# A change to a kernel

A Trainium2 kernel in raw Bass. Each change is traced through the code before it is run; then its result is given, and at the end why.

## The inputs

From the reference program:

~~~python
D_MODEL = 1024
BATCH = 1
SEQ = 1024
DEPTH = 1
DEC_BATCH = 1
DEC_SEQ = 32
PAST_LEN = 1024
CHUNK = 64
HA = 8
DKA = 128
DVA = 128
CONV_W = 4
QK_A = HA * DKA
VA = HA * DVA
C_CONV = 2 * QK_A + VA
HB = 8
DHB = 64
WB = HB * DHB
BAND_CHUNKS = 8
BAND_PAST = BAND_CHUNKS * CHUNK
REL_MIN = -(CHUNK - 1)
REL_MAX = 128
N_REL = REL_MAX - REL_MIN + 1
O_Z = C_CONV
O_B = O_Z + VA
O_A = O_B + HA
O_QKV_B = O_A + HA
O_GATE = O_QKV_B + 3 * WB
N_IN = O_GATE + 2 * D_MODEL
N_GROUPS = 4
EXP_PER_GROUP = 4
N_EXPERTS = N_GROUPS * EXP_PER_GROUP
D_EXPERT = 256
TOP_K = 2
ALPHA = (2 * DEPTH) ** 0.25
BETA_INIT = (8 * DEPTH) ** -0.25
LN_EPS = 1e-5
RMS_EPS = 1e-6
kernel_name = 'hybrid_streaming_encoder_step'
~~~

The reference program's inputs, by name, type and shape:

~~~text
x_prompt: float32 [1, 1024, 1024]
x_sample: float32 [1, 32, 1024]
c_prompt: float32 [1, 1024]
c_sample: float32 [1, 1024]
state_conv_a: float32 [1, 1, 3, 3072]
state_gdn: float32 [1, 1, 8, 128, 128]
cache_k_b: float32 [1, 1, 512, 8, 64]
cache_v_b: float32 [1, 1, 512, 8, 64]
ln_in_g: float32 [1024]
ln_in_b: float32 [1024]
w_mod: float32 [1, 1024, 6144]
b_mod: float32 [1, 6144]
w_in: float32 [1, 1024, 7696]
conv_w: float32 [1, 4, 3072]
a_log: float32 [1, 8]
dt_bias: float32 [1, 8]
gdn_norm_w: float32 [1, 128]
rel_bias: float32 [1, 8, 192]
w_up_a: float32 [1, 1024, 1024]
w_up_b: float32 [1, 512, 1024]
w_out: float32 [1, 1024, 1024]
ln1_g: float32 [1, 1024]
ln1_b: float32 [1, 1024]
w_rg: float32 [1, 1024, 4]
b_rg: float32 [1, 4]
w_re: float32 [1, 1024, 16]
b_re: float32 [1, 16]
w_gate_e: float32 [1, 16, 1024, 256]
w_up_e: float32 [1, 16, 1024, 256]
w_down_e: float32 [1, 16, 256, 1024]
ln2_g: float32 [1, 1024]
ln2_b: float32 [1, 1024]
~~~

## The kernel

This version passes the check below. Parts that the changes do not touch are left out, as marked.

~~~python
from contextlib import ExitStack
import numpy as np
import concourse.bass as bass
from concourse import mybir
F32 = mybir.dt.float32
F32R = mybir.dt.float32r
ALU = mybir.AluOpType
ACT = mybir.ActivationFunctionType
AX = mybir.AxisListType
P = 128
D = 1024
KD = D // P
PR = 1024
SR = 32
ROWS = PR + SR
TILES = PR // P + 1
PAD = TILES * P
NJ = 3
NW = ROWS // NJ
PIN = PR - 2 * NW
HA = 8
CH = 64
# ... lines 23 to 29 left out
PAIRS = HB // 2
BAND = 512
KT = BAND // P + 1
# ... lines 33 to 37 left out
MAXCH = 32
TCH = MAXCH + 4
RING = 4
TAB_E, TAB_S, TAB_END, TAB_N = 0, TCH, 2 * TCH, 2 * TCH + NE
# ... lines 42 to 68 left out
        self.nc, self.ctx, self.d = nc, ctx, dram
# ... lines 70 to 86 left out
def sb(nc, ctx, name, shape, dtype=F32):
    return ctx.enter_context(nc.sbuf_tensor(name, shape, dtype))
def plain(ap):
    return ap.bitcast(F32)
def split_matmul(pe, out, lhsT, rhs, start, stop):
    (lh, ll), (rh, rl) = lhsT, rhs
    pe.matmul(out, lh, rh, start=start, stop=False)
    pe.matmul(out, lh, rl, start=False, stop=False)
    return pe.matmul(out, ll, rh, start=False, stop=stop)
# ... lines 96 to 101 left out
def phase_entry(nc, c):
    d = c.d
    COLS = 512
# ... lines 105 to 107 left out
    TAB, FIRST, W = d["table"].shape[1], P - CH, KT * P
# ... lines 109 to 111 left out
    with ExitStack() as ctx:
# ... lines 113 to 118 left out
        mod = [sb(nc, ctx, f"mod{i}", [P, COLS]) for i in range(2)]
# ... lines 120 to 141 left out
        stat_done, std_done, xn, turned, xT_in, hx_done, sx_done, last_done, hi_done, hi_v, lo_done = (
            c.sem("n_" + n) for n in ("stat", "std", "xn", "turned", "xTin", "hx", "sx", "last", "hi", "hiv", "lo"))
# ... lines 144 to 146 left out
        with nc.Block() as block:
            @block.sync
            def _(sp):
# ... lines 150 to 177 left out
                for lo, hi in ((C_ID + 1, C_M16), (C_M16 + 1, NCONST)):
                    sp.dma_start(c.consts[:, lo:hi, :], d["consts"][:, lo:hi, :]).then_inc(rest_in, 16)
                sp.wait_ge(tab_out, 16)
                for h in range(HB):
                    row = d["table"][h, 0:W]
                    sp.dma_start(d["toeplitz"][h], bass.AP(row.tensor, row.offset, [[1, P], [1, W]])).then_inc(c.toep, 16)
                sp.wait_ge(rest_in, 32)
            @block.scalar
            def _(act):
# ... lines 187 to 198 left out
                def weights(w):
                    act.wait_ge(g_raw, 16 * (w + 1))
                    act.activation(c.w2[w][0][:, :, :], c.wraw[:, :, :], ACT.Copy).then_inc(g_high, 1)
                def modulation(q):
# ... lines 203 to 205 left out
                    act.activation(mod[q % 2][:, :], psm[:, :], ACT.Copy).then_inc(m_taken, 1)
# ... lines 207 to 242 left out
                for n in range(NJ):
                    act.wait_ge(b_ready, n + 1)
                    act.activation(rT[:, n * NW:(n + 1) * NW], pb[n], ACT.Copy).then_inc(b_taken, 1)
# ... lines 246 to 337 left out
            def _(dve):
# ... lines 339 to 379 left out
                def weights(w):
                    dve.wait_ge(g_high, w + 1)
                    hi, lo = c.w2[w]
                    dve.tensor_tensor(lo[:, :, :], c.wraw[:, :, :], plain(hi[:, :, :]), ALU.subtract).then_inc(g_split, 1)
                def low(k):
# ... lines 385 to 388 left out
                    hi, lo = (m[:, k, :] for m in c.hT)
                    dve.tensor_tensor(lo, xT[:, k, :], plain(hi), ALU.subtract).then_inc(lo_done, 1)
                dve.wait_ge(tab_in, 16)
                end = FIRST + NREL
                for lo, hi, src in ((0, FIRST, tab[:, 0:1].to_broadcast([HB, FIRST])), (FIRST, end, tab[:, :]),
                                    (end, TAB, tab[:, NREL - 1:NREL].to_broadcast([HB, TAB - end]))):
                    dve.tensor_scalar(tab8[:, lo:hi], src, INV, None, ALU.mult).then_inc(tab_made, 1)
# ... lines 396 to 433 left out
def phase_deltanet(nc, c):
# ... lines 435 to 444 left out
    QB, KB, VB, ZB = range(4)
# ... lines 446 to 466 left out
    def slot_steps(h, n):
        per = 4 if h == HA - 1 else 6 if h in (-1, HA - 2) else 8
        total = start(h + 1) - start(h)
        lo, hi = (min(per * i, 3 * i + 6 if h == HA - 1 else total, total) for i in (n, n + 1))
# ... lines 471 to 480 left out
    use, count = {}, [0] * NGRP
# ... lines 482 to 491 left out
    with ExitStack() as ctx:
# ... lines 493 to 495 left out
        wraw, w2 = c.wraw, c.w2
# ... lines 497 to 521 left out
        S = [buf(f"S{i}", [P, P]) for i in range(2)]
# ... lines 523 to 531 left out
        bank = [c.banks[:, i, :] for i in range(8)]
        pj, stg, ob, sw = (bank[0], bank[6]), bank[1:4], bank[4:6], bank[7]
# ... lines 534 to 570 left out
        with nc.Block() as block:
            @block.sync
            def _(sp):
                for dst, src in ((cw, d["conv_w"]), (cst, d["conv_state"])):
                    sp.dma_start(dst[:, :, :, :], src).then_inc(s["small"], 16)
# ... lines 576 to 594 left out
                for h in range(-1, HA):
# ... lines 596 to 608 left out
                    if h == HA - 1:
                        sp.wait_ge(s["pj_taken"], 2 + NJ * (jobs.index((h, VB)) + 1))
# ... lines 611 to 616 left out
                    sp.dma_start(d["ya"][h], yat[:, 0:ROWS]).then_inc(c.ya_out, 16)
# ... lines 618 to 620 left out
            def _(act):
                def high(w):
# ... lines 623 to 625 left out
                    if w > 2:
                        act.wait_ge(s["pj_ready"], NJ * (w - 2))
                    act.activation(w2[w % 2][0][:, :, :], wraw[:, :, :], ACT.Copy).then_inc(s["w_high"], 1)
                def take(i):
                    (h, b), j = jobs[i // NJ], i % NJ
                    if i >= NJ:
                        act.wait_ge(s["pj_ready"], i + 1 - NJ)
# ... lines 633 to 637 left out
                    else:
# ... lines 639 to 642 left out
                        elif j < 2:
                            x = act.activation(raw[b][:, CW - 1 + j * NW:CW - 1 + (j + 1) * NW], src[:, 0:NW], ACT.Copy)
                        else:
                            act.activation(raw[b][:, SOFF - CW + 1:SOFF], cst[:, h, b, :], ACT.Copy)
                            act.activation(raw[b][:, SOFF:SOFF + SR], src[:, PIN:NW], ACT.Copy)
                            act.activation(c.tail[:, h, b, 0:3], src[:, PIN - 3:PIN], ACT.Copy)
                            act.activation(c.tail[:, h, b, 3:6], src[:, NW - 3:NW], ACT.Copy)
                            x = act.activation(raw[b][:, CW - 1 + 2 * NW:CW - 1 + PR], src[:, 0:PIN], ACT.Copy)
                    x.then_inc(s["pj_taken"], 1)
                    if j == NJ - 1:
                        high(i // NJ + 2)
                def tap(a, b):
                    act.wait_ge(s["pj_taken"], 2 + NJ * (jobs.index((a, b)) + 1))
                    if a > 0:
                        last = "T_V" if b == VB else "QK"
                        act.wait_ge(full[NGRP - 1], use[a - 1, last, NGRP - 1] + 1)
# ... lines 659 to 662 left out
                def silu(a, b):
                    act.wait_ge(s[f"conv{b}"], a + 1)
                    act.activation(f[b][:, 0:PR], f[b][:, 0:PR], ACT.Silu)
                    act.activation(f[b][:, PR:ROWS], f[b][:, SCONV:SCONV + SR], ACT.Silu).then_inc(s["actv"], 1)
# ... lines 667 to 669 left out
                def prep(a):
                    if a > 0:
                        tap(a, QB)
                    yield
                    silu(a, KB)
                    yield
                    act.wait_ge(s["dm_min"], a + 1)
                    act.activation(Dm[:, :], Dm[:, :], ACT.Exp).then_inc(s["dm"], 1)
                    yield
# ... lines 679 to 685 left out
                    yield
                    silu(a, QB)
                    square(a)
                    yield
# ... lines 690 to 693 left out
                    yield
                    yield
# ... lines 696 to 698 left out
                    yield
# ... lines 700 to 708 left out
                def evacuate_upper(a, stage, dst):
                    up = HALVES[0]
                    for g in range(NGRP):
                        src = take_from(act, a, stage, g)
                        act.activation(dst(g), src[up, 0:G3 * HB2].rearrange("p (t n) -> p t n", n=HB2),
# ... lines 714 to 783 left out
            def _(pool):
                def low(w):
# ... lines 786 to 788 left out
                    hi, lo = w2[w % 2]
                    pool.tensor_tensor(lo[:, :, :], wraw[:, :, :], plain(hi[:, :, :]), ALU.subtract).then_inc(s["w_split"], 1)
# ... lines 791 to 810 left out
            def _(pe):
                def products(ws):
                    for w in ws:
                        if w >= EARLY:
                            weights_split(pe, w)
                        for j in range(NJ):
                            i = NJ * w + j
                            pe.wait_ge(s["pj_taken"], NJ + 1 if i == NJ + 1 else i + 1)
                            for k in range(KD):
                                mm = split_matmul(pe, pj[i % 2][:, 0:NW], [m[:, k, :] for m in w2[w % 2]],
                                                  c.h(k, j * NW, (j + 1) * NW), start=(k == 0), stop=(k == KD - 1))
                                if k == KD - 1:
                                    mm.then_inc(s["pj_ready"], 1)
                                yield
# ... lines 825 to 861 left out
                def prep(a):
                    yield
                    yield
                    pe.wait_ge(s["actv"], 3 * a + 1)
                    stage(a, "KK", mul(f[KB], f[KB]))
                    yield
                    yield
                    yield
                    norms(a)
                    yield
                    stage(a, "T_K", turn(f[KB]))
                    yield
# ... lines 874 to 964 left out
            def _(dve):
# ... lines 966 to 988 left out
                def low(w):
                    dve.wait_ge(s["w_high"], w - EARLY + 1)
                    hi, lo = w2[w % 2]
                    dve.tensor_tensor(lo[:, :, :], wraw[:, :, :], plain(hi[:, :, :]), ALU.subtract).then_inc(s["w_split_v"], 1)
# ... lines 993 to 997 left out
                def prep(a):
# ... lines 999 to 1001 left out
                    yield
                    tap(a, KB, 3)
                    yield
# ... lines 1005 to 1009 left out
                    yield
                    tap(a, QB, 1)
                    yield
                    tap(a, QB, 2)
                    tap(a, QB, 3)
                    yield
                    low(first_job[a - 1] + 1)
                    yield
# ... lines 1018 to 1021 left out
                    yield
# ... lines 1023 to 1027 left out
                    yield
# ... lines 1029 to 1038 left out
                    yield
# ... lines 1040 to 1042 left out
                    yield
# ... lines 1044 to 1053 left out
                    yield
                    for j in range(5, 8):
                        eliminate(j)
                    yield
# ... lines 1058 to 1062 left out
                    yield
# ... lines 1064 to 1066 left out
                    yield
# ... lines 1068 to 1071 left out
                    yield
# ... lines 1073 to 1075 left out
                    yield
                    tap(a, VB, 2)
                    tap(a, VB, 3)
                def combine(a, stage, dst, other, op):
                    for g in range(NGRP):
                        src = take_from(dve, a, stage, g)
                        dve.tensor_tensor(grp(dst, g), src[:, 0:W3], grp(other, g), op).then_inc(free[g], 1)
                def rows_scaled(a, g):
                    return c1[:, G3 * g:G3 * g + G3].unsqueeze(2).to_broadcast([P, G3, HB2])
                def plus_rt(a, stage, dst):
                    for g in range(NGRP):
                        src = take_from(dve, a, stage, g)
                        dve.tensor_tensor(dst(g), src[:, 0:G3 * HB2], hgrp(RT, g), ALU.add).then_inc(free[g], 1)
# ... lines 1089 to 1132 left out
                def output(h, name):
# ... lines 1134 to 1142 left out
                    if name == "T_O":
                        if h > 0:
                            dve.wait_ge(c.ya_out, 16 * h)
                        dve.wait_ge(s["pj_taken"], 2 + NJ * (jobs.index((h, ZB)) + 1))
                        for g in range(NGRP):
                            src = take_from(dve, h, "T_O", g)
                            lo, hi = g * W3, min((g + 1) * W3, ROWS)
                            dve.scalar_tensor_tensor(out=yat[:, lo:hi], in0=src[:, 0:hi - lo], scalar=nw[:, 0:1],
                                                     in1=zs[:, lo:hi], op0=ALU.mult, op1=ALU.mult).then_inc(free[g], 1)
# ... lines 1152 to 1188 left out
                for i, sem in enumerate((s["pj_taken"], s["o_taken"])):
                    dve.memset(ssq[:, 1, i:i + 1], 0.0).then_inc(sem, 2)
                for b in range(3):
                    st.mark(dve.memset(raw[b][:, 0:CW - 1], 0.0))
                    st.mark(dve.memset(f[b][:, ROWS:PAD], 0.0))
# ... lines 1194 to 1210 left out
                            dve.tensor_copy(S[1][:, :], sw[:, P:2 * P]).then_inc(s["S"], 1)
# ... lines 1212 to 1237 left out
def phase_attention(nc, c):
    d = c.d
    W = KT * P
    NKS = BAND + SR
    SCALE = float(DHB) ** -0.5
    ORDER = (2, 0, 1)
    FILL = 2
    with ExitStack() as ctx:
        def buf(name, shape, dtype=F32):
            return sb(nc, ctx, name, shape, dtype)
        yb = [buf(f"yb{i}", [P, ROWS]) for i in range(2)]
        w = [buf(f"wa{i}", [P, KD, P]) for i in range(2)] + [c.wraw]
        w2 = [c.w2[1 - c.ahead], [buf(f"wa1_{n}", [P, KD, P], F32R) for n in ("high", "low")], c.w2[c.ahead]]
        qT = [c.raw[0], buf("qT1", [P, PAD])]
        kT = [c.raw[1], buf("kT1", [P, ROWS])]
        vT = c.raw[2]
        v = [buf(f"v{i}", [P, TILES, P]) for i in range(2)]
        kc, vc = buf("kc", [P, BAND]), buf("vc", [P, BAND // P, P])
        bias, brev = buf("bias", [P, 2, W]), buf("brev", [P, 2, W])
        x = [buf(f"sx{i}", [P, W]) for i in range(2)]
        pr = [[buf(f"pr{i}{j}", [P, W]) for j in range(2)] for i in range(2)]
        pt = [buf(f"pt{i}", [P, W]) for i in range(2)]
        waits, warm = buf("waits", [P, 1]), buf("exp_warm", [P, 1])
# ... lines 1261 to 1279 stand in the diff
        wm_in = [c.sem(f"a_wm{i}") for i in range(RM)]
        xt, l0 = spare[0:2], spare[2:4]
        x_in, x0_out = ([c.sem(f"a_{n}{i}") for i in range(2)] for n in ("xin", "x0out"))
        l0_in, x_centred, x_made = (c.sem("a_" + n) for n in ("l0", "xcentred", "xmade"))
        STEPS = {1: 2, 2: 1, 3: 2, 4: 1, 5: 2, 6: 1, 7: 2, 8: 1, 9: 2, 10: 2}
        def keys(t):
            if t == TILES - 1:
                return 0, KT, NKS
            first = max(0, t - KT + 1)
            return first, t - first + 1, (t - first + 1) * P
        def bcol(t):
            return 0 if t == TILES - 1 else (KT - keys(t)[1]) * P
        def unit(p, t, e):
            return 2 * (TILES * p + t) + e + 1
# ... lines 1294 to 1297 left out
        def job(p, o, j):
            return 3 * NJ * (p - 1) + NJ * o + j + 1
        with nc.Block() as block:
            @block.sync
            def _(sp):
# ... lines 1303 to 1314 left out
                def cache(p):
                    if p > 0:
                        sp.wait_ge(s["y_ready"], tile(p - 1, TILES - 1))
                    sp.dma_start(kc[:, :], d["k_cache"][p]).then_inc(s["k_in"], 16)
                    sp.dma_start(vc[:, :, :], d["v_cache"][p]).then_inc(s["v_in"], 16)
                def outputs(p):
                    if p > 0:
                        sp.wait_ge(s["pj_taken"], job(p, 2, NJ - 1))
                    sp.wait_ge(s["vt_taken"], NJ * p + NJ)
                    i = p % 2
                    sp.dma_start(d["kb_p"][p], kT[i][:, PR - BAND:PR]).then_inc(s["kv_out"], 16)
                    sp.dma_start(d["kb_s"][p], kT[i][:, PR:ROWS]).then_inc(s["kv_out"], 16)
                    nt = (PR - BAND) // P
# ... lines 1328 to 1341 left out
                def gate_rows(folded):
                    out = d["gate_rows"].rearrange("(g s k) c -> g s (k c)", g=4, s=2)
                    sp.wait_ge(s["part"] if folded else s["m_taken"], 3 if folded else 4)
                    for g, sec in enumerate(ROW_SECTIONS):
                        if (g in (1, 2)) == folded:
                            for n in (2 * sec, 2 * sec + 1):
                                m, lo = n // 4, n % 4 * 32
                                sp.dma_start(out[g][:, n % 2 * 512:n % 2 * 512 + 512], mod[lo:lo + 2, m - 1, :]).then_inc(s["rows_out"], 16)
# ... lines 1350 to 1355 left out
                for j in range(4):
                    sp.dma_start(mod[32 * j:32 * j + 2, :, :], rows[j, 1:3].unsqueeze(0).to_broadcast([2, 2, 512])).then_inc(s["bm_in"], 16)
                for p in range(PAIRS):
                    if p == PAIRS - 1:
                        sp.wait_ge(s["sc_ready"], tile(p - 1, TILES - 1))
# ... lines 1361 to 1395 left out
            def _(act):
                def high(p, o):
# ... lines 1398 to 1401 left out
                    if p > 1:
                        act.wait_ge(s["pj_ready"], job(p - 1, o, NJ - 1))
                    act.activation(w2[b][0][:, :, :], w[b][:, :, :], ACT.Copy).then_inc(s["w_high"], 1)
                def take(p, o, j):
                    act.wait_ge(s["pj_ready"], job(p, o, j))
                    dst = (qT[p % 2], kT[p % 2], vT)[ORDER[o]]
                    if ORDER[o] == 2:
                        act.wait_ge(s["vt_ready"], NJ * p)
                    if ORDER[o] == 0 and p >= 2:
                        act.wait_ge(s["sc_ready"], tile(p - 2, TILES - 1))
# ... lines 1412 to 1418 stand in the diff
                        act.wait_ge(s["y_ready"], tile(p - 2, TILES - 1))
                        act.wait_ge(s["kv_out"], 64 * (p - 1))
                    dst, src = v[p % 2], v_bank[p][j].rearrange("p (t n) -> p t n", n=P)
                    if j < NJ - 1:
                        a = act.activation(dst[:, NJ * j:NJ * j + NJ, :], src, ACT.Copy)
                    else:
                        act.activation(dst[0:SR, TILES - 1, :], src[0:SR, 2, :], ACT.Copy)
                        a = act.activation(dst[:, NJ * j:NJ * j + 2, :], src[:, 0:2, :], ACT.Copy)
                    a.then_inc(s["vt_taken"], 1)
                def soft(p, t, e):
                    nk = keys(t)[2]
                    act.wait_ge(s["x_ready"], unit(p, t, e))
                    if tile(p, t) > 2:
                        act.wait_ge(s["pt_ready"], unit(p, t, e) - 4)
                    act.activation(pr[tile(p, t) % 2][e][:, 0:nk], x[e][:, 0:nk], ACT.Exp, scale=SCALE, bias=num[:, e, 1:2],
                                   accum_out=num[:, e, 2:3]).then_inc(s["p_ready"], 1)
                def turned(p, t, e):
                    n = keys(t)[1]
                    act.wait_ge(s["pt_ready"], unit(p, t, e))
# ... lines 1438 to 1441 left out
                    else:
                        act.activation(pt[e][0:SR, BAND:W], pst[0:SR, BAND:W], ACT.Copy)
                        a = act.activation(pt[e][:, 0:BAND], pst[:, 0:BAND], ACT.Copy)
# ... lines 1445 to 1448 left out
                for p in range(PAIRS):
                    for i in range(TILES + 2):
                        if p == PAIRS - 1 and i in GATE_AT:
                            g = GATE_AT.index(i)
                            act.wait_ge(s["g_in"], 16 * g + 16)
                            act.wait_ge(s["pj_ready"], job(p, g, NJ - 1))
                            act.activation(c.w2[c.ahead ^ g][0][:, :, :], c.wraw[:, :, :], ACT.Copy).then_inc(s["g_high"], 1)
# ... lines 1456 to 1469 left out
                for n in range(NJ):
                    act.wait_ge(s["g_ready"], n + 1)
                    act.activation(c.first_gate[:, n * NW:(n + 1) * NW], gate_bank[n][:, 0:NW], ACT.Copy)
            @block.gpsimd
            def _(pool):
# ... lines 1475 to 1482 left out
                    pool.dma_start(m[:, :], row.partition_broadcast(P)).then_inc(l0_in, 16)
                load(0)
                for t in range(TILES):
                    if t + 1 < TILES:
                        load(t + 1)
                    pool.wait_ge(x_made, t + 1)
# ... lines 1489 to 1503 stand in the diff
                        yield
# ... lines 1505 to 1511 stand in the diff
                    if j > 0 and p > 0:
                        pe.wait_ge(s["vt_taken"], NJ * p + j)
                    for t in range(NJ * j, NJ * j + NJ):
                        r = rows_of(t)
                        tr = pe.transpose(v_bank[p][j][0:r, (t - NJ * j) * P:(t - NJ * j + 1) * P],
                                          vT[:, t * P:t * P + r], c.consts[:, C_ID, :])
                    tr.then_inc(s["vt_ready"], 1)
                def scores(p, t):
                    if t == 0 and p == 0:
                        pe.wait_ge(s["qz"], 1)
                    elif t == 0:
                        pe.wait_ge(s["pj_taken"], job(p, 2, NJ - 1))
                    if t > 0 or p > 0:
                        pe.wait_ge(s["x_ready"], unit(p, t, 0) - 1)
# ... lines 1526 to 1540 stand in the diff
                    pe.wait_ge(s["p_norm"], unit(p, t, e))
                    if unit(p, t, e) > 1:
                        pe.wait_ge(s["pt_taken"], unit(p, t, e) - 1)
                    else:
                        pe.wait_ge(s["vt_taken"], NJ)
                    for k in range(n):
                        m = SR if t == TILES - 1 and k == n - 1 else P
                        tr = pe.transpose(pst[0:m, k * P:(k + 1) * P], pr[tile(p, t) % 2][e][:, k * P:k * P + m], c.consts[:, C_ID, :])
                    tr.then_inc(s["pt_ready"], 1)
                def values(p, t, vjobs):
                    first, n, _ = keys(t)
                    pe.wait_ge(s["pt_taken"], unit(p, t, 1))
                    if t > 0 or p > 0:
                        pe.wait_ge(s["y_taken"], tile(p, t) - 1)
                    pe.wait_ge(s["vt_taken"], vjobs)
# ... lines 1556 to 1570 left out
                def modulation():
                    pe.wait_ge(s["pj_taken"], job(PAIRS - 1, 2, NJ - 1))
                    for i in range(MSTEPS):
                        k = i % KD
                        for half in range(2):
                            n = 2 * i + half
                            pe.wait_ge(wm_in[n % RM], 16 * (n // RM + 1))
# ... lines 1578 to 1591 stand in the diff
                            if k == KD - 1:
                                mm.then_inc(s["g_ready"], 1)
                            yield
                gate = gates()
                def gate_steps(count):
                    for _ in range(count):
                        next(gate, None)
                for p in range(PAIRS):
# ... lines 1600 to 1603 left out
                    for i in range(TILES + 2):
                        if i < TILES:
                            scores(p, i)
                        vjob = p + 1 < PAIRS and NJ <= i < 2 * NJ
                        if vjob:
                            pe.wait_ge(s["y_taken"], tile(p, i - 3))
                            turn_v(p + 1, i - NJ)
                        last = p == PAIRS - 1
                        step(0 if last else FILL)
                        if i >= 2:
                            values(p, i - 2, NJ * (p + 1) + (i - NJ + 1 if vjob else NJ if p + 1 < PAIRS and i >= 2 * NJ else 0))
# ... lines 1615 to 1625 stand in the diff
                        if last and i == TILES:
                            gate_steps(2)
                gate_steps(NJ * KD)
            @block.vector
            def _(dve):
                PER = 4 + 4 * TILES
                dve.memset(mod[:, :, :], 0.0).then_inc(s["bm_zero"], 1)
                dve.memset(qT[0][:, ROWS:PAD], 0.0)
                dve.memset(qT[1][:, ROWS:PAD], 0.0).then_inc(s["qz"], 1)
                def soft(st, p, t, e):
                    nk, b0 = keys(t)[2], bcol(t)
                    if unit(p, t, e) > 2:
                        dve.wait_ge(s["p_ready"], unit(p, t, e) - 2)
                    dve.wait_ge(s["sc_ready"], tile(p, t))
                    dve.memset(waits[:, :], 0.0)
                    st.link(dve.tensor_tensor_reduce(x[e][:, 0:nk], sc[e][:, 0:nk], bias[:, e, b0:b0 + nk],
                                                     1.0, -3.0e38, ALU.add, ALU.max, num[:, e, 0:1]))
                    dve.tensor_scalar(num[:, e, 1:2], num[:, e, 0:1], -SCALE, None, ALU.mult).then_inc(s["x_ready"], 1)
                def norm(st, p, t, e):
                    nk = keys(t)[2]
                    dve.wait_ge(s["p_ready"], unit(p, t, e))
                    st.link(dve.reciprocal(num[:, e, 3:4], num[:, e, 2:3]))
                    pn = pr[tile(p, t) % 2][e][:, 0:nk]
                    dve.tensor_scalar(pn, pn, num[:, e, 3:4], None, ALU.mult).then_inc(s["p_norm"], 1)
# ... lines 1650 to 1666 left out
                    dve.wait_ge(x_centred, t + 1)
                    dve.scalar_tensor_tensor(out=rows[0:r, :], in0=rows[0:r, :], scalar=c.rstd0[0:r, t:t + 1], in1=l0[1][0:r, :],
                                             op0=ALU.mult, op1=ALU.add).then_inc(x_made, 1)
                def take_mod(m):
                    if m == 0:
                        dve.wait_ge(s["bm_in"], 64)
# ... lines 1673 to 1679 stand in the diff
                    dve.wait_ge(s["l1_rows"], 64)
                    dve.wait_ge(s["m_taken"], 4)
                    dve.tensor_tensor(brev[64:P, 0, 0:512], offset, scale, ALU.mult).then_inc(s["part"], 1)
                    dve.wait_ge(s["part"], 1)
                    dve.tensor_tensor(shift, shift, brev[64:P, 0, 0:512], ALU.add).then_inc(s["part"], 1)
                    dve.tensor_tensor(scale, scale, gain, ALU.mult).then_inc(s["part"], 1)
                def low(p, o):
                    b = ORDER[o]
                    dve.wait_ge(s["w_high"], split(p, o))
                    if p > 1:
                        dve.wait_ge(s["pj_ready"], job(p - 1, o, NJ - 1))
                    dve.tensor_tensor(w2[b][1][:, :, :], w[b][:, :, :], plain(w2[b][0][:, :, :]),
                                      ALU.subtract).then_inc(s["w_split"], 1)
                st = Chain(dve, s["chain"])
                def turned_bias(p):
# ... lines 1695 to 1699 left out
                    for e in range(2):
                        st.mark(dve.memset(bias[CH:P, e, 0:CH], -1e30))
                        st.mark(dve.memset(bias[0:CH, e, W - CH:W], -1e30))
                    st.wait()
                turned_bias(0)
                for p in range(PAIRS):
                    for i in range(TILES + 2):
# ... lines 1707 to 1710 left out
                        if p == PAIRS - 1 and i in GATE_AT:
                            g = GATE_AT.index(i)
                            hi, lo = c.w2[c.ahead ^ g]
                            dve.wait_ge(s["g_high"], g + 1)
                            dve.wait_ge(s["pj_ready"], job(p, g, NJ - 1))
                            dve.tensor_tensor(lo[:, :, :], c.wraw[:, :, :], plain(hi[:, :, :]), ALU.subtract).then_inc(s["g_split"], 1)
# ... lines 1717 to 1734 left out
def phase_merge(nc, c):
# ... lines 1736 to 1743 left out
    with ExitStack() as ctx:
        raw = [c.wraw, sb(nc, ctx, "wx1", [P, KD, P])]
        w2 = [c.w2[c.ahead], c.w2[1 - c.ahead]]
        yraw = [sb(nc, ctx, f"y_raw{i}", [P, ROWS]) for i in range(RAW_Y)]
        yb2 = [nc.alloc_sbuf_tensor_at(f"yb_{n}", [P, PAIRS, ROWS], F32R, offset=c.wo_at + i * PAIRS * ROWS * 4)
               for i, n in enumerate(("high", "low"))]
        gate = [c.mixT, sb(nc, ctx, "gate_b", [P, KD, ROWS])]
        psg = [ctx.enter_context(nc.psum_tensor(f"pg{i}", [P, 512], F32)) for i in range(RG)]
        psu = [ctx.enter_context(nc.psum_tensor(f"pu{i}", [P, 512], F32)) for i in range(RU)]
# ... lines 1753 to 1764 left out
        def cols(n):
            return slice(n * NW, (n + 1) * NW)
# ... lines 1767 to 1773 left out
        with nc.Block() as block:
# ... lines 1775 to 1802 left out
            def _(pe):
                def product(j, lead, out, rhs):
                    for n in range(NJ):
                        for k in range(depth(j)):
                            if n == 0 and j > 1 and k in (0, depth(j) // 2):
                                pe.wait_ge(w_split, 2 * (j - 2) + 1 + k // (depth(j) // 2))
                            if n == 0 and j in lead:
                                pe.wait_ge(y_split, lead[j] + k + 1)
                            if k == 0:
                                yield n
                            mm = split_matmul(pe, out(n)[:, 0:NW], [m[:, k, :] for m in w2[j % 2]], rhs(k, n),
                                              start=(k == 0), stop=(k == depth(j) - 1))
                        yield mm
                for j in range(1, B0):
                    step = product(j, {}, lambda n: psg[(NJ * j + n) % RG], lambda k, n: c.h(k, n * NW, (n + 1) * NW))
# ... lines 1818 to 1821 left out
                for j in range(B0, JOBS):
                    ys = yb2 if j < A0 else c.hT
                    first = NJ * (j - B0)
                    step = product(j, {B0: 0, A0: PAIRS}, lambda n: psu[(first + n) % RU], lambda k, n: [m[:, k, cols(n)] for m in ys])
# ... lines 1826 to 1835 left out
            def _(act):
                def high(j):
                    free(act, j - 2)
                    for h in range(2):
                        act.wait_ge(w_in[j % 2][h], 16 * (j // 2))
                        act.activation(w2[j % 2][0][:, half(j, h), :], raw[j % 2][:, half(j, h), :], ACT.Copy).then_inc(w_high, 1)
                act.activation(gate[0][:, 0, :], c.first_gate[:, :], ACT.Sigmoid).then_inc(g_taken, NJ)
                for j in range(JOBS):
                    if 0 < j < B0:
                        for n in range(NJ):
                            act.wait_ge(g_ready, NJ * (j - 1) + n + 1)
                            act.activation(gate[j % 2][:, j // 2, cols(n)], psg[(NJ * j + n) % RG][:, 0:NW], ACT.Sigmoid).then_inc(g_taken, 1)
# ... lines 1848 to 1853 left out
            def _(dve):
                def low(j):
                    free(dve, j - 2)
                    hi, lo = w2[j % 2]
                    for h in range(2):
                        dve.wait_ge(w_high, 2 * (j - 2) + h + 1)
                        dve.tensor_tensor(lo[:, half(j, h), :], raw[j % 2][:, half(j, h), :], plain(hi[:, half(j, h), :]),
                                          ALU.subtract).then_inc(w_split, 1)
                for j in range(JOBS):
                    if j == B0:
                        dve.wait_ge(g_taken, NJ * B0)
                    if j >= B0:
                        q = 1 if j < A0 else 0
                        row = (j - B0) % KD
                        for n in range(NJ):
                            use, g = NJ * (j - B0) + n, gate[q][:, row, cols(n)]
                            dve.wait_ge(u_ready, use + 1)
                            dve.tensor_tensor(g, psu[use % RU][:, 0:NW], g, ALU.mult).then_inc(u_taken, 1)
# ... lines 1872 to 1876 left out
                    for i in y_after(j):
                        hi, lo = y_parts(i)
                        dve.wait_ge(y_high, i + 1)
                        dve.tensor_tensor(lo, yraw[i % RAW_Y][:, :], plain(hi), ALU.subtract).then_inc(y_split, 1)
                dve.wait_ge(mixed, NJ * KD)
def phase_residual(nc, c):
# ... lines 1883 to 1888 left out
    with ExitStack() as ctx:
# ... lines 1890 to 1906 left out
        psy = [ctx.enter_context(nc.psum_tensor(f"py{i}", [P, 1024], F32)) for i in range(2)]
        pst = ctx.enter_context(nc.psum_tensor("pt_x1", [P, KD, P], F32))
        psr = ctx.enter_context(nc.psum_tensor("p_rt", [P, 512], F32))
        psg = ctx.enter_context(nc.psum_tensor("p_g", [P, 512], F32))
# ... lines 1911 to 1921 left out
        with nc.Block() as block:
            @block.sync
            def _(sp):
# ... lines 1925 to 1940 left out
                for i in range(TILES + 1):
# ... lines 1942 to 1944 left out
                    if i >= 1:
                        u = i - 1
                        for ready, dst, src, out in ((h2_ready, d["h2"], h2, h_out), (x1_ready, d["x1"], x1, x_out)):
                            sp.wait_ge(ready, i)
                            sp.dma_start(dst[place(u), :], src[u % 2][0:rows_at(u), :]).then_inc(out[u % 2], 16)
# ... lines 1950 to 1953 left out
            def _(pe):
                def sample():
                    pe.wait_ge(c.wo_in, 16 * KD // 2)
                    for k in range(KD):
                        for q in range(4):
                            mm = pe.matmul(flat2(pst[:, :, :])[q * GRP:(q + 1) * GRP, 0:QW], c.mixT[:, k, PR:ROWS],
# ... lines 1960 to 1990 left out
                for i in range(1, TILES):
# ... lines 1992 to 1994 left out
                    def product(k, h):
                        return split_matmul(pe, psy[i % 2][:, h * 512:(h + 1) * 512], [m[:, k, :] for m in mix2[i % 2]],
                                            [w[:, k, h * 512:(h + 1) * 512] for w in wo2], start=(k == 0), stop=(k == KD - 1))
                    if i == 1:
                        for k in range(KD):
                            pe.wait_ge(wo_low, k + 1)
                            for h in range(2):
                                mm = product(k, h)
                        mm.then_inc(y_ready, 2)
                    else:
                        for h in range(2):
                            for k in range(KD):
                                mm = product(k, h)
# ... lines 2008 to 2156 left out
def dispatch(nc, c, psc, pso, pse):
# ... lines 2158 to 2232 left out
    def route(dve, tabled, routed):
# ... lines 2234 to 2277 left out
        for i, k in enumerate((1, 2, 4, 8)):
            dst = end[i % 2]
            st.mark(dve.tensor_copy(dst[:, 0:k], src[:, 0:k]))
            st.link(dve.tensor_tensor(dst[:, k:NE], src[:, k:NE], src[:, 0:NE - k], ALU.add))
            src = dst
# ... lines 2283 to 2310 left out
        for at in (TAB_E, TAB_S):
# ... lines 2312 to 2330 left out
def phase_experts(nc, c):
# ... lines 2332 to 2334 left out
    with ExitStack() as ctx:
# ... lines 2336 to 2400 left out
        with nc.Block() as block:
            @block.sync
            def _(sp):
# ... lines 2404 to 2420 left out
                with sp.Fori(1, NE // RING) as m:
                    for e in range(RING):
                        last = sp.value_load(c.table[0:1, bass.ds(RING * m + (e - RING + TAB_END), 1)], min_val=0, max_val=MAXCH)
                        sp.wait_ge(dn, last + 2)
# ... lines 2425 to 2432 left out
                for dst, src in ((c.lng2, d["ln2_g"]), (c.lnb2, d["ln2_b"])):
                    sp.dma_start(dst[:, :], src.partition_broadcast(P)).then_inc(c.ln_in, 16)
# ... lines 2435 to 2662 left out
    same, blk = r // P == col // P, r // 16 == col // 16
# ... lines 2664 to 2726 left out
def build(nc, d):
    with ExitStack() as ctx:
# ... lines 2729 to 2731 left out
        c.one = sb(nc, ctx, "one", [P, 1])
# ... lines 2733 to 2736 left out
        c.table = ctx.enter_context(nc.sbuf_tensor("table", [1, NTAB], mybir.dt.int32))
        c.mv0, c.rstd0 = sb(nc, ctx, "mv0", [P, TILES, 2]), sb(nc, ctx, "rstd0", [P, TILES])
        c.ya_out = ctx.enter_context(nc.semaphore("ya_out"))
        c.toep = ctx.enter_context(nc.semaphore("toep"))
        with ExitStack() as mixers, ExitStack() as inputs:
# ... lines 2742 to 2745 left out
            with ExitStack() as part, ExitStack() as mid:
# ... lines 2747 to 2749 left out
                with ExitStack() as first:
# ... lines 2751 to 2753 left out
                    c.raw = [mid.enter_context(nc.sbuf_tensor(f"raw{i}", [P, PAD if i == 0 else RAW], F32, side="right"))
# ... lines 2755 to 2759 left out
            mixers.enter_context(nc.sbuf_tensor("wo_room", [P, 2 * PAIRS, ROWS], F32, side="right"))
            c.wo_at = nc.sbuf_top
            c.wo = nc.alloc_sbuf_tensor_at("wo_raw", [P, KD, D], F32, offset=c.wo_at)
            c.wo_in = ctx.enter_context(nc.semaphore("wo_in"))
# ... lines 2764 to 2767 left out
        c.ln_in = ctx.enter_context(nc.semaphore("l2_in"))
        with ExitStack() as part:
# ... lines 2770 to 2772 left out
            c.w_in = [ctx.enter_context(nc.semaphore(f"w_in{i}")) for i in range(RING)]
# ... lines 2774 to 2776 left out
            c.g_in = [ctx.enter_context(nc.semaphore(f"g_in{i}")) for i in range(2)]
            c.idx_ready, c.pool_done = (ctx.enter_context(nc.semaphore(n)) for n in ("idx_ready", "pool_done"))
# ... lines 2779 to 2800 left out
~~~

## The check

Each version is built for the chip and then run in the instruction-level simulator with its race detector on. The run must end, and the outputs must be finite and agree with the reference within bounds. A version can fail by a data race, a semaphore race, a deadlock, NaN or inf, wrong values, a read of memory that it has not written, or a refusal by the build. The simulator fills memory that was never written with NaN and refuses most reads of bytes that still belong to an earlier tile. The race detector takes semaphore waits and drains, with what follows from them, as order. Queue order serves between TensorE's matmuls and transposes, except in the row-tile case below; on another engine it does not order a compute instruction's write after an earlier compute instruction's read, whatever the distance. It also counts as data races, when nothing orders them, two engines on one PSUM bank and 32-partition quadrant, reads included; two matmuls from different row tiles of one tiling mode into one bank and quadrant; and two Pool instructions in which different Q7 cores both read or both write the same 16 partitions, the cores being counted from each operand's start partition. A wait on an engine's compute instruction covers its earlier compute instructions. Most reads of SBUF or PSUM bytes last written under another tensor's name are refused, padding included.

## Change 1, to the kernel above

~~~diff
--- before.py
+++ after.py
@@ -1261,19 +1261,20 @@
         num = buf("num", [P, 2, 4])
         mod = buf("mod2", [P, 2, 512])
         spare = [buf(f"spare{i}", [P, D]) for i in range(4)]
-        sc = [ctx.enter_context(nc.psum_tensor(f"sc{i}", [P, 1024], F32)) for i in range(2)]
+        score = ctx.enter_context(nc.psum_tensor("scores", [P, 3 * 512], F32))
+        sc = [score[:, 0:W], score[:, 3 * 512 - W:3 * 512]]
         pst = ctx.enter_context(nc.psum_tensor("pst", [P, 1024], F32))
         psy = ctx.enter_context(nc.psum_tensor("psy", [P, 512], F32))
-        pj = ctx.enter_context(nc.psum_tensor("pja", [P, 512], F32))
+        pj = [ctx.enter_context(nc.psum_tensor(f"pja{i}", [P, 512], F32)) for i in range(2)]
         s = {n: c.sem("a_" + n) for n in (
             "w0", "w1", "w2", "w_high", "w_split", "bias_in", "bias", "k_in", "v_in", "yb_out", "kv_out",
-            "pj_ready", "pj_taken", "vt_ready", "vt_taken", "sc_ready", "x_ready", "p_ready", "p_norm", "pt_ready",
+            "pj_ready", "pj_taken", "vt_ready", "vt_taken", "sc_ready", "first_keys", "x_ready", "p_ready", "p_norm", "pt_ready",
             "pt_taken", "y_ready", "y_taken", "chain", "qz", "bm_in", "bm_zero", "g_in", "g_high", "g_split", "g_ready", "m_step",
             "m_taken", "rows_out", "l1_rows", "part")}
         early = [flat2(w[b][:, :, :]) for b in range(2)] + [spare[i][:, :] for i in range(4)]
         ring = early + [m[:, 0:D] for m in (qT[0], kT[0], flat2(v[0][:, :, :]))]
         v_bank = [[psy[:, 0:NJ * P], pst[:, 0:NJ * P], pst[:, 512:512 + NJ * P]]] + [[psy[:, 0:NJ * P]] * NJ] * (PAIRS - 1)
-        gate_bank = [sc[0][:, 0:512], sc[0][:, 512:1024], sc[1][:, 0:512]]
+        gate_bank = [pj[1], score[:, 0:512], score[:, 2 * 512:3 * 512]]
         GATE_AT = (2, TILES + 1)
         c.first_gate = nc.alloc_sbuf_tensor_at("gate_first", [P, ROWS], F32, offset=c.vT_at)
         RM, MSTEPS = len(ring), 2 * KD
@@ -1412,7 +1413,7 @@
                     if ORDER[o] == 1 and p >= 2:
                         act.wait_ge(s["sc_ready"], tile(p - 2, TILES - 1))
                         act.wait_ge(s["kv_out"], 64 * (p - 1))
-                    act.activation(dst[:, j * NW:(j + 1) * NW], pj[:, 0:NW], ACT.Copy).then_inc(s["pj_taken"], 1)
+                    act.activation(dst[:, j * NW:(j + 1) * NW], pj[job(p, o, j) % 2][:, 0:NW], ACT.Copy).then_inc(s["pj_taken"], 1)
                 def take_v(p, j):
                     act.wait_ge(s["vt_ready"], NJ * p + j + 1)
                     if p >= 2:
@@ -1489,15 +1490,15 @@
                     pool.dma_start(d["x0"][place(t), :], xt[t % 2][0:rows_of(t), :]).then_inc(x0_out[t % 2], 16)
             @block.tensor
             def _(pe):
-                def product(p, o, j, out):
+                def product(p, o, j):
                     b = ORDER[o]
                     if j == 0 and (p > 1 or o > 0):
                         pe.wait_ge(s["w_split"], split(p, o))
                     n = job(p, o, j)
-                    if n > 1:
-                        pe.wait_ge(s["pj_taken"], n - 1)
+                    if n > 2:
+                        pe.wait_ge(s["pj_taken"], n - 2)
                     for k in range(KD):
-                        mm = split_matmul(pe, out[:, 0:NW], [m[:, k, :] for m in w2[b]],
+                        mm = split_matmul(pe, pj[n % 2][:, 0:NW], [m[:, k, :] for m in w2[b]],
                                           c.h(k, j * NW, (j + 1) * NW), start=(k == 0), stop=(k == KD - 1))
                         if k == KD - 1:
                             mm.then_inc(s["pj_ready"], 1)
@@ -1505,7 +1506,7 @@
                 def products(p):
                     for o in range(3):
                         for j in range(NJ):
-                            yield from product(p, o, j, pj)
+                            yield from product(p, o, j)
                 def turn_v(p, j):
                     if j == 0 and p > 0:
                         pe.wait_ge(s["pj_taken"], job(p, 0, NJ - 1))
@@ -1526,15 +1527,19 @@
                     first, n, nk = keys(t)
                     if t == TILES - 1:
                         pe.wait_ge(s["k_in"], 16 * p + 16)
-                    cuts = [(0, min(nk, BAND))] + ([(BAND, nk)] if nk > BAND else [])
-                    for a, b in cuts:
-                        for e in range(2):
+                    whole = BAND if t == TILES - 1 else nk
+                    for e, a, b in ((0, 0, min(nk, BAND)), (1, 0, min(nk, P)), (1, min(nk, P), whole), (1, whole, nk), (0, min(nk, BAND), nk)):
+                        if a < b:
                             lo, hi = e * DHB, e * DHB + DHB
                             if t < TILES - 1:
                                 rhs = kT[p % 2][lo:hi, first * P + a:first * P + b]
                             else:
-                                rhs = kc[lo:hi, :] if a == 0 else kT[p % 2][lo:hi, PR:ROWS]
+                                rhs = kc[lo:hi, a:b] if a < BAND else kT[p % 2][lo:hi, PR:ROWS]
+                            if e == 0 and a > 0:
+                                pe.wait_ge(s["first_keys"], (TILES - KT + 1) * p + t - KT + 2)
                             mm = pe.matmul(sc[e][:, a:b], qT[p % 2][lo:hi, t * P:(t + 1) * P], rhs, start=True, stop=True)
+                            if e == 1 and a == 0 and nk > BAND:
+                                mm.then_inc(s["first_keys"], 1)
                     mm.then_inc(s["sc_ready"], 1)
                 def turn(p, t, e):
                     n = keys(t)[1]
@@ -1578,14 +1583,15 @@
                         if i == KD:
                             pe.wait_ge(s["m_taken"], 2)
                         for j in range(4):
-                            mm = pe.matmul(pj[32 * j:32 * j + 32, :], c.sc[:, k, :],
+                            mm = pe.matmul(pj[0][32 * j:32 * j + 32, :], c.sc[:, k, :],
                                            ring[(2 * i + j // 2) % RM][:, j % 2 * 512:j % 2 * 512 + 512], start=(k == 0), stop=(k == KD - 1))
                         mm.then_inc(s["m_step"], 1)
                         yield
                 def gates():
-                    pe.wait_ge(s["x_ready"], unit(PAIRS - 1, TILES - 1, 1))
                     pe.wait_ge(s["g_split"], 1)
                     for n in range(NJ):
+                        if n == 1:
+                            pe.wait_ge(s["x_ready"], unit(PAIRS - 1, TILES - 1, 1))
                         for k in range(KD):
                             mm = split_matmul(pe, gate_bank[n][:, 0:NW], [m[:, k, :] for m in c.w2[c.ahead]],
                                               c.h(k, n * NW, (n + 1) * NW), start=(k == 0), stop=(k == KD - 1))
@@ -1615,11 +1621,15 @@
                         step(min(1, STEPS.get(i, 0)) if last else FILL)
                         if last and i >= TILES:
                             gate_steps(1)
+                        if last and 4 <= i < TILES:
+                            gate_steps(1)
                         if 1 <= i <= TILES:
                             turn(p, i - 1, 0)
                         step(max(0, STEPS.get(i, 0) - 1) if last else FILL)
                         if last and i == TILES:
                             gate_steps(2)
+                        if last and 4 <= i < TILES:
+                            gate_steps(1)
                         if 1 <= i <= TILES:
                             turn(p, i - 1, 1)
                         step(0 if last else FILL)
@@ -1673,7 +1683,7 @@
                     dve.wait_ge(s["m_step"], KD * (m + 1))
                     for h in range(2):
                         lo, sec = 64 * h, 2 * (m + 1) + h
-                        dve.scalar_tensor_tensor(out=mod[lo:lo + 64, m, :], in0=pj[lo:lo + 64, :], scalar=1.0 if sec in (2, 4, 5) else 0.0,
+                        dve.scalar_tensor_tensor(out=mod[lo:lo + 64, m, :], in0=pj[0][lo:lo + 64, :], scalar=1.0 if sec in (2, 4, 5) else 0.0,
                                                  in1=mod[lo:lo + 64, m, :], op0=ALU.add, op1=ALU.add).then_inc(s["m_taken"], 1)
                 def fold():
                     scale, shift, gain, offset = mod[0:64, 1, :], mod[64:P, 0, :], brev[0:64, 0, 0:512], brev[0:64, 1, 0:512]
~~~

### Trace

1. Hunks in order.
- H1: `sc` becomes two views of one three-bank tensor `score`; `pj` becomes two banks; new semaphore `first_keys`; `gate_bank` becomes `pj[1]`, `score[:, 0:512]`, `score[:, 1024:1536]`.
- H2: ScalarE `take` reads `pj[job % 2]`.
- H3, H4: `product` writes `pj[n % 2]` and waits `pj_taken >= n - 2`.
- H5: `scores` gets five cuts in a new order, with a wait on and an increment of `first_keys`.
- H6: `modulation` writes `pj[0]`; the `x_ready` wait in `gates` moves to `n == 1`.
- H7: two extra `gate_steps(1)` per trip for `4 <= i < TILES` in the last pair.
- H8: `take_mod` reads `pj[0]`.

2. Constants and space. NW = 352, TILES = 9, PAIRS = 4, KT = 5, W = 640, NKS = 544. PSUM banks: `score` 3, `pst` 2, `psy` 1, `pj` 2, total 8, exactly the eight available. Call the score banks A (columns 0:512), B (512:1024), C (1024:1536). `sc[0]` is columns 0:640: A, plus B 512:640. `sc[1]` is columns 896:1536: its 0:128 lies in B (896:1024), its 128:640 is all of C.

3. Cuts in `scores`, by hand.
- t = 0, nk = 128: (0,0,128) in A, (1,0,128) in B; the other three are empty.
- t = 3, nk = 512: A; B; (1,128,512) in C 1024:1408.
- t = 4..7, nk = 640: A; B 896:1024; (1,128,640) C whole, 512 columns; (1,640,640) empty; (0,512,640) B 512:640.
- t = 8, nk = 544, whole = 512: A from `kc[0:512]`; B from `kc[0:128]`; C from `kc[128:512]`; (1,512,544) C 1408:1440 from `kT[PR:ROWS]`; (0,512,544) B 512:544.

No output crosses a bank, and every column 0:nk of both views is written before `sc_ready`. Every matmul is `start=True, stop=True`. The Trainium skill, "PSUM — Partial Sum Buffer", states that such a start clears the written-bits of the bank, not the data, so the second write into B leaves the first one's values.

4. Do two row tiles write bank B together? e = 0 uses partitions 0:64, e = 1 uses 64:128. Both write B only when nk > 512. The e = 1 write increments `first_keys` for t = 4..8, five times per pair. The wait value is 5p + t − 3: (p0,t4) 1, (p0,t8) 5, (p1,t4) 6, (p3,t8) 20. Each equals the count right after that tile's own increment, which is issued earlier on the queue. The `sc_ready` increment falls on the last e = 0 cut there, so no matmul carries both increments. Across tiles, the next tile waits `x_ready >= unit(p,t,0) - 1`, which is unit (t−1, e = 1); that follows the VectorE wait on `sc_ready` of tile t−1. Both orders hold.

5. VectorE reads of `score`. Both `soft` reads follow `sc_ready` and precede the `x_ready` value that the next `scores` waits for. Only VectorE reads `sc`, so B being shared by the two views brings in no second engine.

6. Double-buffered `pj`. Job n writes bank n % 2 after `pj_taken >= n - 2`, the take of the same bank's previous job. Jobs 1 and 2 are first users. `take` waits `pj_ready >= n` and reads the same parity. Job numbers run 1..27 continuously (job(3,2,2) = 18 + 6 + 2 + 1 = 27), so parity alternates across pairs. The weight-overwrite waits on `pj_ready` keep their values.

7. `modulation` into `pj[0]` starts with `pj_taken >= 27`, so job 26's read is complete. `i == KD` waits `m_taken >= 2`. `take_mod` reads `pj[0]` after `m_step`. Writer and reader agree.

8. Gate group 0 now writes `pj[1]`, last used by job 27 and read by ScalarE in `take(3,2,2)`. `gates` itself waits only on `g_split >= 1`. That increment follows `g_high >= 1` and `pj_ready >= job(3,0,2)` = 21, with ScalarE's `g_high` activation at p = 3, i = 2. Does anything order the write after the take of job 27? In `scores(3,0)`: `pe.wait_ge(s["pj_taken"], job(p, 2, NJ - 1))` = 27, issued at i = 0, long before the first gate step at i = 4. That line closes it. No deadlock arises from the earlier `g_split` wait: the i = 2 work of ScalarE and VectorE depends on TensorE work already issued before trip 4.

9. Counting gate steps. The generator yields 24 times. New: i = 4..8, two each, 10 steps. Steps 1 to 8 are group n = 0. Step 9, the first call at i = 8, enters n = 1: it waits `x_ready >= unit(3,8,1)` = 2(27 + 8) + 2 = 72, then writes bank A. `scores(3,8)` is issued at the top of trip 8, so A and C are overwritten only after their last reads. At i = 9 five more steps (15), at i = 10 one (16), and the final `gate_steps(24)` runs the remaining 8.

10. Can `x_ready` reach 72 while TensorE stands at that wait? It stands before `turn(3,7,0)` in trip 8. Formerly the wait sat in trip 9, after both turns of tile 7. VectorE `soft(3,8,1)` needs `p_ready >= 70`, ScalarE `soft(3,7,1)`, and `sc_ready` of tile 8, already issued. ScalarE `soft(3,7,1)` needs `x_ready >= 70` and `pt_ready >= 66`, from `turn(3,5,1)` in trip 6. VectorE instructions ahead of it: `norm(3,7,e)` needs `p_ready` 69 and 70; a take of values for tile 5 needs `values(3,5)`, issued before step 9; `take_mod` needs `m_step`. Modulation steps by trip: STEPS sums to 8 by the first `step` of... i = 1..5 give 2+1+2+1+2 = 8, so `take_mod(0)` is satisfied by trip 5; 16 is reached only at trip 10.

11. The remaining risk is ScalarE's queue. `turned(3,7,e)` waits `pt_ready` 69 and 70, which TensorE has not issued. A cycle needs something on the path to `x_ready` 72 behind it. By the printed waits that path uses only `p_ready` up to 70, and `turn(3,7,e)` itself needs `p_norm` of that unit, hence `soft(3,7,e)`. `turn(3,7,1)` waits `pt_taken >= 69`. If ScalarE issued `turned(3,7,0)` before `soft(3,7,1)`, or VectorE issued `norm(3,8,0)` before `soft(3,8,1)` with ScalarE's `soft(3,8,0)` behind `turned(3,7,0)`, the cycle would close. The loop bodies of ScalarE (lines 1456 to 1469) and VectorE (1707 to 1710, 1717 on) are left out. The TensorE schedule, scores for tile i and turns for tile i−1 in trip i, puts `soft(3,7,·)` one trip before `turned(3,7,·)`. The second ordering is not settled by printed lines.

12. Final reads. ScalarE copies `gate_bank[n][:, 0:NW]` after `g_ready >= n + 1`: `pj[1]`, A, C are three different banks, so reading one while TensorE writes the next does not collide. Each group starts with `start=(k == 0)` alone in its bank; interleaved matmuls go to other banks. Group 0 reads `c.w2[c.ahead]` after `g_split >= 1`, while gate 1 writes the other buffer.

13. Weighing. No printed line shows a fault. The riskiest new accesses are the e = 0 write into bank B, closed by the `first_keys` wait at 5p + t − 3, and the gate write into `pj[1]`, closed by `pj_taken >= 27` in `scores(3,0)`. The open possibility is a deadlock at the `x_ready >= 72` wait, now reached in trip 8, which depends on omitted queue orders. The version is expected to pass, with deadlock the likeliest alternative.

Verdict before the run: it passes the check (chance of passing: 66 in 100).

### Result

The version passed the check. It also gave the right result on a Trainium2 chip.

## Why change 1 passed

A near version failed with a data race:

~~~text
PsumBankConflict: PSUM bank conflict (core 0): PE WRITE(scores) and the earlier PE WRITE(scores) both use PSUM bank 1, partitions 0-31, and nothing orders them: the earlier instruction is PE instruction #4459 and engine PE is only synchronized with PE instructions through #4441. PSUM collision: two Tensor Engine matmuls from different row tiles (stationary operands at SBUF partitions 0 and 64, tiling mode 64x128) write the same PSUM bank quadrant (partitions 0-127 and 0-127) without ordering. The PE array runs different row tiles of one tiling mode concurrently; on trn2 this is NRT error 1004 (PSUM_COLLISION) at 4 or more fp32 columns per matmul and silently wrong sums at 1-2 columns.
[cut]
~~~

From that version to this one:

~~~diff
--- before.py
+++ after.py
@@ -1269,5 +1269,5 @@
         s = {n: c.sem("a_" + n) for n in (
             "w0", "w1", "w2", "w_high", "w_split", "bias_in", "bias", "k_in", "v_in", "yb_out", "kv_out",
-            "pj_ready", "pj_taken", "vt_ready", "vt_taken", "sc_ready", "x_ready", "p_ready", "p_norm", "pt_ready",
+            "pj_ready", "pj_taken", "vt_ready", "vt_taken", "sc_ready", "first_keys", "x_ready", "p_ready", "p_norm", "pt_ready",
             "pt_taken", "y_ready", "y_taken", "chain", "qz", "bm_in", "bm_zero", "g_in", "g_high", "g_split", "g_ready", "m_step",
             "m_taken", "rows_out", "l1_rows", "part")}
@@ -1528,8 +1528,6 @@
                     if t == TILES - 1:
                         pe.wait_ge(s["k_in"], 16 * p + 16)
-                    parts = [(0, 0, min(nk, BAND)), (1, min(nk, P), min(nk, BAND)), (0, min(nk, BAND), nk), (1, 0, min(nk, P)), (1, min(nk, BAND), nk)]
-                    if t < TILES - 1:
-                        parts = parts[0:1] + [(1, min(nk, P), nk)] + parts[2:4]
-                    for e, a, b in parts:
+                    whole = BAND if t == TILES - 1 else nk
+                    for e, a, b in ((0, 0, min(nk, BAND)), (1, 0, min(nk, P)), (1, min(nk, P), whole), (1, whole, nk), (0, min(nk, BAND), nk)):
                         if a < b:
                             lo, hi = e * DHB, e * DHB + DHB
@@ -1538,5 +1536,9 @@
                             else:
                                 rhs = kc[lo:hi, a:b] if a < BAND else kT[p % 2][lo:hi, PR:ROWS]
+                            if e == 0 and a > 0:
+                                pe.wait_ge(s["first_keys"], (TILES - KT + 1) * p + t - KT + 2)
                             mm = pe.matmul(sc[e][:, a:b], qT[p % 2][lo:hi, t * P:(t + 1) * P], rhs, start=True, stop=True)
+                            if e == 1 and a == 0 and nk > BAND:
+                                mm.then_inc(s["first_keys"], 1)
                     mm.then_inc(s["sc_ready"], 1)
                 def turn(p, t, e):
~~~

Packing both score views into three banks makes `sc[0]` (columns 0:640) and `sc[1]` (896:1536) share the middle bank, 512:1024. The two heads take their stationary operands from partitions 0:64 and 64:128, so they are different row tiles. The rule is in the message and in the Trainium skill, "PSUM — Partial Sum Buffer": different row tiles of one tiling mode may not write one bank and quadrant together, and queue order does not separate them.

Both heads write that bank when nk > 512, for t = 4..8. The near version issued `(0, min(nk, BAND), nk)` directly before `(1, 0, min(nk, P))` with no wait. These cuts match the message: they are the only writes of `scores` from stationary partitions 0 and 64 into one bank with no wait between them, since writes of different tiles are ordered through `sc_ready` and `x_ready`. The instruction numbers in the message are not tied to printed lines. The unchanged kernel gave each head its own two-bank tensor and needed no such order.

This version issues the e = 1 cut first with `mm.then_inc(s["first_keys"], 1)`, and the e = 0 cut waits `pe.wait_ge(s["first_keys"], (TILES - KT + 1) * p + t - KT + 2)`. That is 5p + t − 3, running 1 to 20, the count reached by the same tile's increment. No run of the reordering without the wait is shown; by the check's rule the two writes would still be unordered.

The trace in hindsight. The forecast was right. Step 4 decided it: it found the shared bank, the two row tiles and the wait values 1, 5, 6, 20, which recount correctly. Step 8's order for `pj[1]`, through `pj_taken >= 27` in `scores(3,0)`, also stands in the printed code.

Steps 10 and 11 rested on left-out ScalarE and VectorE loop bodies, and step 11 inferred the place of `soft(3,7,·)` from TensorE's schedule. The completed run settles that doubt: the `x_ready >= 72` wait reached in trip 8 closes no cycle.

To carry over. When PSUM views are packed so that matmuls of one tiling mode with stationary operands at different start partitions land in one bank and quadrant, map each cut to its bank and check that a wait that covers the earlier matmul, or an explicit drain, stands between the two writes; for a semaphore incremented by the earlier matmul, as here, check the wait value counted per tile.
